# A change to a kernel

A Trainium2 kernel in Tile for eight cores. Each change is traced through the code before it is run; then its result is given, and at the end why.

## The inputs

From the reference program:

~~~python
D_MODEL = 1024
BATCH = 1
SEQ = 512
DEPTH = 2
HEAD_DIM = 64
ROPE_THETA = 10000.0
NORM_EPS = 1e-6
D_FF = 4 * D_MODEL
Q_BLOCK = 128
A_HEADS = D_MODEL // (2 * HEAD_DIM)
IDX_HEADS = 4
DSA_TOPK = 256
B_HEADS = D_MODEL // (2 * HEAD_DIM)
B_KV_GROUPS = 2
CMP_BLOCK = 32
CMP_STRIDE = 16
CMP_HIDDEN = 256
SLC_BLOCK = 64
SLC_TOPN = 16
WINDOW = 512
C_HEADS = D_MODEL // (2 * HEAD_DIM)
EVEN_SPLITS = (A_HEADS * HEAD_DIM, HEAD_DIM, HEAD_DIM, IDX_HEADS * HEAD_DIM, HEAD_DIM, IDX_HEADS, B_HEADS * HEAD_DIM, 6 * B_KV_GROUPS * HEAD_DIM, 3 * B_HEADS)
EVEN_IN = sum(EVEN_SPLITS)
EVEN_MIX = (A_HEADS + B_HEADS) * HEAD_DIM
ODD_MIX = C_HEADS * 2 * HEAD_DIM
ODD_IN = 3 * ODD_MIX
kernel_name = 'hybrid_dsa_nsa_diffattn_trunk'
_drawn_inputs = setup_float32
def setup_float32(seed: int = 0) -> dict:
    key = jax.random.key(0)
    ks = jax.random.split(key, 16)
    ne = (DEPTH + 1) // 2
    no = DEPTH // 2
    def nrm(k, shape, fan_in):
        return jax.random.normal(k, shape, jnp.float32) * (fan_in ** -0.5)
    def gain(k, shape):
        return 1.0 + 0.05 * jax.random.normal(k, shape, jnp.float32)
    return {
        'x': jax.random.normal(ks[0], (BATCH, SEQ, D_MODEL), jnp.float32),
        'mix_norm_g': gain(ks[1], (DEPTH, D_MODEL)),
        'mlp_norm_g': gain(ks[2], (DEPTH, D_MODEL)),
        'even_w_in': nrm(ks[3], (ne, D_MODEL, EVEN_IN), D_MODEL),
        'even_cmp_pe': 0.02 * jax.random.normal(ks[4], (ne, 2, CMP_BLOCK, HEAD_DIM), jnp.float32),
        'even_cmp_w1': nrm(ks[5], (ne, 2, CMP_BLOCK * HEAD_DIM, CMP_HIDDEN), CMP_BLOCK * HEAD_DIM),
        'even_cmp_w2': nrm(ks[6], (ne, 2, CMP_HIDDEN, HEAD_DIM), CMP_HIDDEN),
        'even_w_out': nrm(ks[7], (ne, EVEN_MIX, D_MODEL), EVEN_MIX),
        'odd_w_in': nrm(ks[8], (no, D_MODEL, ODD_IN), D_MODEL),
        'odd_lambda': 0.1 * jax.random.normal(ks[9], (no, 4, HEAD_DIM), jnp.float32),
        'odd_subln_g': gain(ks[10], (no, 2 * HEAD_DIM)),
        'odd_w_out': nrm(ks[11], (no, ODD_MIX, D_MODEL), ODD_MIX),
        'mlp_w_up': nrm(ks[12], (DEPTH, D_MODEL, D_FF), D_MODEL),
        'mlp_w_down': nrm(ks[13], (DEPTH, D_FF, D_MODEL), D_FF),
        'final_norm_g': gain(ks[14], (D_MODEL,)),
    }
def setup_float32(seed=0):
    import zlib
    import numpy as np
    out = dict(_drawn_inputs(seed))
    spreads = {}
    factors = {'even_cmp_pe': 8.0, 'odd_lambda': 8.0}
    for name, (base, spread) in spreads.items():
        noise = np.random.default_rng([zlib.crc32(name.encode()), seed]).standard_normal(out[name].shape)
        drawn = base * np.exp(spread * noise) if base else spread * noise
        out[name] = jnp.asarray(drawn.astype(out[name].dtype))
    for name, factor in factors.items():
        out[name] = (out[name] * factor).astype(out[name].dtype)
    return out
def setup_inputs():
    return {k: jnp.asarray(v).astype(jnp.bfloat16) for k, v in setup_float32(0).items()}
~~~

## The kernel

This version passes the check below.

~~~python
import math
import numpy as np
import concourse.bass as bass
from concourse import mybir
from concourse.kernels.custom_comms import mesh
F32 = mybir.dt.float32
BF = mybir.dt.bfloat16
ALU = mybir.AluOpType
ACTF = mybir.ActivationFunctionType
AXL = mybir.AxisListType
AX = ("core_a", "core_b", "hbm")
GROUPS = [list(range(8))]
BIG = 1.0e30
EPS = 1e-6
LAMBDA_INIT = 0.8 - 0.6 * math.exp(-0.3)
def DBG(tc, name, ap):
    pass
def input_shard_spec():
    return {
        "x": (None, AX, None),
        "mlp_w_up": (None, None, AX),
        "mlp_w_down": (None, AX, None),
    }
def _tables():
    import ml_dtypes
    inv = (1.0 / (10000.0 ** (np.arange(0, 64, 2, dtype=np.float32) / np.float32(64)))).astype(np.float32)
    ang = np.arange(512, dtype=np.float32)[:, None] * inv[None, :]
    cos, sin = np.cos(ang).astype(np.float32), np.sin(ang).astype(np.float32)
    p = np.arange(128)
    d = p % 64
    sgn = np.where(d < 32, -1.0, 1.0).astype(np.float32)[:, None]
    cosT = cos.T[d % 32]
    sinT = sin.T[d % 32] * sgn
    ident = np.eye(128, dtype=np.float32)
    shared = np.concatenate([cosT, sinT], axis=1).astype(np.float32)
    core = np.zeros((8, 128, 416), np.float32)
    cmask = np.zeros((8, 128, 512), np.float32)
    q = p % 64
    for r in range(8):
        t = r * 64 + q
        s = (p // 64)[:, None] * 256 + np.arange(256)[None, :]
        core[r, :, 0:256] = np.where(s <= t[:, None], -1e-30 * s, -BIG)
        n = np.arange(32)
        core[r, :, 256:288] = np.where((16 * n[None] + 31 <= t[:, None]) & (n[None] < 31), 0.0, -BIG)
        dd = np.arange(64)
        core[r, :, 288:352] = cos[t[:, None], dd[None, :] % 32]
        core[r, :, 352:416] = sin[t[:, None], dd[None, :] % 32] * np.where(dd < 32, -1.0, 1.0)[None, :]
        key = np.arange(512)
        cmask[r] = np.where(key[None, :] <= t[:, None], 0.0, -BIG)
    bft = np.zeros((128, 8, 128), np.float32)
    bft[:, 0] = ident
    k = np.arange(128)
    for h, i in ((0, 1), (1, 6)):
        bft[:, i] = (k[:, None] % 64 == k[None, :] % 64) & (k[:, None] // 64 == h)
    bft[:, 2] = 1.0
    partner = (k // 64) * 64 + (k % 64 + 32) % 64
    bft[partner, 3, k] = 1.0
    bft[:, 4] = np.where(k[None, :] <= k[:, None], 0.0, -BIG)
    for s in range(2):
        for h in range(2):
            bft[h * 64 + 2 * np.arange(32) + s, 5, s * 32 + np.arange(32)] = 1.0
    bft[:, 7] = bft[:, 1] + bft[:, 6]
    return shared, core, cmask.astype(ml_dtypes.bfloat16), bft.astype(ml_dtypes.bfloat16)
def kernel(tc, ins, outs):
    from contextlib import ExitStack
    with ExitStack() as es:
        _body(tc, ins, outs[0], es)
def _body(tc, ins, out, es):
    nc = tc.nc
    pool = es.enter_context(tc.sbuf_pool(name="main", bufs=1))
    tmp = es.enter_context(tc.sbuf_pool(name="tmp", bufs=2))
    psp = es.enter_context(tc.psum_pool(name="psum", bufs=8))
    V, S, T, P = nc.vector, nc.scalar, nc.tensor, nc.gpsimd
    def sb(shape, dt, name, tag=None):
        return pool.tile(shape, dt, name=name, tag=tag or name)
    def tt(shape, dt, name, bufs=2):
        return tmp.tile(shape, dt, name=name, tag=name, bufs=bufs)
    def ps():
        return psp.tile([128, 512], F32, name="ps", tag="ps")
    def psb():
        return psp.tile([128, 1024], BF, name="psb", tag="ps")
    shared_np, core_np, cmask_np, bft_np = _tables()
    shared_d = nc.inline_tensor(shared_np, name="tab_shared")
    core_d = nc.inline_tensor(core_np, name="tab_core")
    cmask_d = nc.inline_tensor(cmask_np, name="tab_cmask")
    bft_d = nc.inline_tensor(bft_np, name="tab_bf")
    S.preload_act_table_set("natural_log_exp_and_others")
    xr = sb([128, 1024], BF, "xr")
    nc.sync.dma_start(out=xr[0:64, :], in_=ins["x"][0])
    gain0 = sb([8, 128], BF, "gain0")
    nc.scalar.dma_start(out=gain0[:], in_=ins["mix_norm_g"][0].rearrange("(c p) -> c p", p=128))
    bft = sb([128, 8, 128], BF, "bft")
    nc.scalar.dma_start(out=bft[:, 0:1, :], in_=bft_d[:, 0:1, :])
    ident, e2a, ones, rperm, tri, sel, e2b, e2s = (bft[:, i, :] for i in range(8))
    E2 = (e2a, e2b)
    w_in = ins["even_w_in"][0].rearrange("(k p) c -> p k c", p=128)
    chunks = [(512, 964), (1476, 1988), (1988, 2268), (964, 1476), (0, 512)]
    wch = [sb([128, 8, b - a], BF, f"w{i}") for i, (a, b) in enumerate(chunks)]
    def load_half(i, hk):
        a, b = chunks[i]
        nc.sync.dma_start(out=wch[i][:, hk : hk + 7 : 2, :], in_=w_in[:, hk : hk + 7 : 2, a:b])
    def load_chunk(i):
        load_half(i, 0)
        load_half(i, 1)
    load_half(0, 0)
    nc.sync.dma_start(out=xr[64:128, :], in_=ins["x"][0])
    load_half(0, 1)
    nc.sync.dma_start(out=bft[:, 1:8, :], in_=bft_d[:, 1:8, :])
    pid = nc.scalar.partition_id()
    core = sb([128, 416], F32, "core")
    core_src = core_d[bass.ds(pid, 1)].rearrange("o p f -> (o p) f")
    nc.scalar.dma_start(out=core[:, 288:416], in_=core_src[:, 288:416])
    load_chunk(1)
    load_chunk(2)
    nc.scalar.dma_start(out=core[:, 0:288], in_=core_src[:, 0:288])
    gain = sb([32, 128], BF, "gain")
    cm = sb([128, 512], BF, "cm")
    shared = sb([128, 1024], F32, "shared")
    pe = sb([32, 128], BF, "pe")
    cw1 = sb([128, 2, 16, 256], BF, "cw1")
    cw2 = sb([128, 2, 2, 64], BF, "cw2")
    wo0 = sb([128, 8, 1024], BF, "wo0")
    ups, downs = [], []
    lamt = sb([128, 4, 64], BF, "lamt")
    slg = sb([128, 1], BF, "slg")
    def hold(dst, src):
        P.tensor_copy(out=dst, in_=src)
    def load_mlp(l, src):
        u = sb([128, 8, 512], BF, f"up{l}", "w1" if l else None)
        dn = sb([128, 4, 1024], BF, f"down{l}", "w3" if l else None)
        ups.append(u)
        downs.append(dn)
        hold(u[0:1, 0, 0:1], src)
        hold(dn[0:1, 0, 0:1], src)
        nc.sync.dma_start(out=u[:], in_=ins["mlp_w_up"][l].rearrange("(k p) f -> p k f", p=128))
        nc.sync.dma_start(out=dn[:], in_=ins["mlp_w_down"][l].rearrange("(k p) f -> p k f", p=128))
    def loads_after_ag2(src):
        hold(pe[0:1, 0:1], src)
        nc.sync.dma_start(out=pe[:], in_=ins["even_cmp_pe"][0].rearrange("k (l s) d -> (k l) (s d)", s=2))
        hold(cm[0:1, 0:1], src)
        nc.sync.dma_start(out=cm[:], in_=cmask_d[bass.ds(pid_s, 1)].rearrange("o p f -> (o p) f"))
        hold(wch[4][0:1, 0, 0:1], src)
        hold(wch[4][0:1, 1, 0:1], src)
        load_chunk(4)
        for kv in range(2):
            hold(cw1[0:1, kv, 0, 0:1], src)
            nc.sync.dma_start(out=cw1[:, kv], in_=ins["even_cmp_w1"][0, kv].rearrange("(l p) f -> p l f", p=128))
        hold(cw2[0:1, 0, 0, 0:1], src)
        nc.sync.dma_start(out=cw2[:], in_=ins["even_cmp_w2"][0].rearrange("k (t p) d -> p k t d", p=128))
        hold(gain[0:1, 0:1], src)
        for i, (nm, l) in enumerate((("mlp_norm_g", 0), ("mix_norm_g", 1), ("mlp_norm_g", 1), ("final_norm_g", None))):
            gsrc = ins[nm][l] if l is not None else ins[nm][:]
            nc.sync.dma_start(out=gain[i * 8 : i * 8 + 8, :], in_=gsrc.rearrange("(c p) -> c p", p=128))
        wo0_src = ins["even_w_out"][0].rearrange("(b g j d) c -> b g d j c", b=2, g=2, j=4)
        for b_ in (1, 0):
            for g in range(2):
                hold(wo0[g * 64 : g * 64 + 1, b_ * 4, 0:1], src)
                nc.sync.dma_start(out=wo0[g * 64 : g * 64 + 64, b_ * 4 : b_ * 4 + 4, :], in_=wo0_src[b_, g])
        load_mlp(0, src)
    def loads_mid(src):
        wqkv = sb([128, 8, 384], BF, "wqkv", "w0")
        hold(wqkv[0:1, 0, 0:1], src)
        odd = ins["odd_w_in"][0].rearrange("(k p) c -> p k c", p=128)
        for i in range(3):
            nc.sync.dma_start(out=wqkv[:, :, i * 128 : i * 128 + 128], in_=odd[:, :, bass.ds(pid_s * 128 + i * 1024, 128)])
        hold(lamt[0:1, 0, 0:1], src)
        nc.sync.dma_start(out=lamt[:], in_=ins["odd_lambda"][0].flatten().partition_broadcast(128).rearrange("p (a b) -> p a b", a=4))
        hold(slg[0:1, 0:1], src)
        nc.sync.dma_start(out=slg[:], in_=ins["odd_subln_g"][0].rearrange("(p o) -> p o", o=1))
        hold(shared[0:1, 0:1], src)
        nc.sync.dma_start(out=shared[:], in_=shared_d[:])
        return wqkv
    def loads_late(src):
        wo1 = sb([128, 8, 1024], BF, "wo1", "cw1")
        hold(wo1[0:1, 0, 0:1], src)
        nc.sync.dma_start(out=wo1[:], in_=ins["odd_w_out"][0].rearrange("(k p) c -> p k c", p=128))
        load_mlp(1, src)
        return wo1
    epst = sb([128, 1], F32, "epst")
    V.memset(epst[:], EPS)
    onet = sb([128, 1], F32, "onet")
    V.memset(onet[:], 1.0)
    wz = sb([128, 512], BF, "wz")
    V.memset(wz[:], 1.0)
    def warm(n):
        p_ = ps()
        for _ in range(n):
            T.matmul(p_[:], wz[:, 0:128], wz[:], start=True, stop=True)
    e2f = sb([128, 128], F32, "e2f")
    P.tensor_copy(out=e2f[:], in_=e2s)
    warm(8)
    pg = psb()
    T.transpose(pg[:, 0:8], gain0[:], ident[0:8, 0:8])
    gT0 = sb([128, 8], F32, "gT0")
    V.tensor_copy(out=gT0[:], in_=pg[:, 0:8])
    px = psb()
    for c in range(8):
        T.transpose(px[:, c * 64 : c * 64 + 64], xr[0:64, c * 128 : c * 128 + 128], ident[0:64, 0:64])
    xg = sb([128, 8, 64], BF, "xg")
    V.tensor_tensor(xg[:], px[:, 0:512].rearrange("p (c t) -> p c t", c=8), gT0[:].unsqueeze(2).to_broadcast([128, 8, 64]), op=ALU.mult)
    xsq = pool.tile([128, 1024], BF, name="xsq", tag="uall0", bufs=1)
    rs = sb([128, 1], F32, "rs0")
    S.activation(xsq[:], xr[:], ACTF.Square, accum_out=rs[:])
    S.activation(rs[:], rs[:], ACTF.Ln, bias=epst[:], scale=1.0 / 1024)
    S.activation(rs[:], rs[:], ACTF.Exp, scale=-0.5)
    csr = sb([128, 2, 2, 64], F32, "csr")
    for i in range(2):
        V.tensor_scalar(csr[:, i].rearrange("p a b -> p (a b)"), core[:, 288:416], rs[:], 0.125 if i else 1.0, op0=ALU.mult, op1=ALU.mult)
    xT = sb([128, 8, 64], BF, "xT")
    V.tensor_copy(out=xT[:].rearrange("p c t -> p (c t)"), in_=px[:, 0:512])
    def norm_T(halves, gi, name):
        sq = tt([128, 8, 64], BF, "nsq", 1)
        hg = tt([128, 8, 64], F32, "nhg", 1)
        def sqr(i):
            S.activation(sq[:, i * 4 : i * 4 + 4, :], halves[i], ACTF.Square)
        def gmul(i):
            cs = slice(i * 4, i * 4 + 4)
            V.tensor_tensor(hg[:, cs, :], halves[i], gT[:, gi * 8 - 8 + i * 4 : gi * 8 - 4 + i * 4].unsqueeze(2).to_broadcast([128, 4, 64]), op=ALU.mult)
        with tc.manual_schedule(engines={mybir.EngineType.Activation, mybir.EngineType.DVE}):
            sqr(0)
            gmul(1)
            sqr(1)
            gmul(0)
        pn = ps()
        for c in range(8):
            T.matmul(pn[:, 0:64], ones, sq[:, c, :], start=(c == 0), stop=(c == 7))
        ln = tt([128, 64], F32, "nln", 1)
        S.activation(ln[:], pn[:, 0:64], ACTF.Ln, bias=epst[:], scale=1.0 / 1024)
        rs = tt([128, 64], F32, "nrs", 1)
        S.activation(rs[:], ln[:], ACTF.Exp, scale=-0.5)
        un = []
        for i in range(2):
            u = pool.tile([128, 4, 64], BF, name=f"{name}{i}", tag=f"un{i}", bufs=2)
            V.tensor_tensor(u[:], hg[:, i * 4 : i * 4 + 4, :], rs[:].unsqueeze(1).to_broadcast([128, 4, 64]), op=ALU.mult)
            un.append(u)
        return un
    def halves_of(h):
        return [h[:, 0:4, :], h[:, 4:8, :]]
    def proj_mm(ci):
        w = wch[ci]
        n = w.shape[2]
        p_ = ps()
        for k in range(4):
            for h_ in range(2):
                T.matmul(p_[h_ * 64 : h_ * 64 + 64, 0:n], xg[:, 2 * k + h_, :], w[:, 2 * k + h_, :], start=(k == 0), stop=(k == 3), skip_group_check=True)
        return p_
    st64 = e2s[:, 0:64]
    h64 = lambda a: a.rearrange("t (h d) -> t h d", d=64)
    def rope_rows(t, srcv, sc_i):
        n = srcv.shape[1]
        V.tensor_tensor(t[0], srcv, csr[:, sc_i, 0, :].unsqueeze(1).to_broadcast([128, n, 64]), op=ALU.mult)
        V.tensor_tensor(
            t[1].rearrange("p h (s d) -> p h s d", s=2),
            srcv.rearrange("p h (s d) -> p h s d", s=2)[:, :, ::-1, :],
            csr[:, sc_i, 1, :].rearrange("p (s d) -> p s d", s=2).unsqueeze(1).to_broadcast([128, n, 2, 32]),
            op=ALU.mult,
        )
    def tr(dst, pieces, rhs):
        for i, a in enumerate(pieces):
            T.matmul(dst, a, rhs, start=(i == 0), stop=(i == len(pieces) - 1), skip_group_check=True)
    p1 = proj_mm(0)
    p1h = h64(p1[:, 0:448])
    tk = sb([128, 2, 2, 64], BF, "tk")
    rope_rows([tk[:, 0], tk[:, 1]], p1h[:, 0:7:6, :], 0)
    r1 = sb([128, 64], BF, "r1")
    S.activation(r1[:], p1[:, 64:128], ACTF.Copy, scale=rs[:])
    wif = sb([128, 4], F32, "wif")
    S.activation(wif[:], p1[:, 448:452], ACTF.Copy, scale=rs[:])
    tq = sb([128, 2, 2, 2, 64], BF, "tq")
    for a in range(2):
        rope_rows([tq[:, 0, :, a, :], tq[:, 1, :, a, :]], p1h[:, 2 + 2 * a : 4 + 2 * a, :], 0)
    tb1 = sb([128, 3, 64], BF, "tb1")
    P.memset(tb1[64:128, 0, :], 0.0)
    pA, pB = ps(), ps()
    for i, h_ in ((0, 1), (1, 0)):
        for g in range(2):
            tr(pA[g * 64 : g * 64 + 64, i * 64 : i * 64 + 64], [tk[:, 0, h_, :], tk[:, 1, h_, :]], st64)
    tr(pB[0:64, 0:64], [r1[:]], st64)
    V.tensor_copy(out=tb1[:, 1:3, :].rearrange("p a b -> p (a b)"), in_=pA[:, 0:128])
    S.copy(tb1[0:64, 0, :], pB[0:64, 0:64])
    kt1 = sb([128, 8, 192], BF, "kt1")
    mesh.tile_mesh_allgather_device(tc, kt1[:], tb1[:].rearrange("p a b -> p (a b)"), "R p f -> S p R f", replica_groups=GROUPS, stream="s0")
    hold(wch[3][0:1, 0, 0:1], tb1[0:1, 1, 0:1])
    hold(wch[3][0:1, 1, 0:1], tb1[0:1, 1, 0:1])
    load_chunk(3)
    pid_s = nc.sync.partition_id()
    qiT = sb([128, 2, 64], BF, "qiT")
    pA = ps()
    for i in range(2):
        tr(pA[:, i * 64 : i * 64 + 64], [tq[:, 0, i].rearrange("p a d -> p (a d)"), tq[:, 1, i].rearrange("p a d -> p (a d)")], st64)
    S.copy(qiT[:].rearrange("p a b -> p (a b)"), pA[:, 0:128])
    p2 = proj_mm(1)
    p2h = h64(p2[:])
    tc_ = sb([128, 2, 2, 64], BF, "tcr")
    ts_ = sb([128, 2, 2, 64], BF, "tsr")
    rope_rows([tc_[:, 0], tc_[:, 1]], p2h[:, 0:2, :], 0)
    rope_rows([ts_[:, 0], ts_[:, 1]], p2h[:, 4:6, :], 0)
    r2 = sb([128, 2, 128], BF, "r2")
    S.activation(r2[:], p2[:].rearrange("p (a b c) -> p a b c", a=2, b=2)[:, :, 1, :], ACTF.Copy, scale=rs[:])
    p3 = proj_mm(2)
    p3h = h64(p3[:, 0:128])
    tw_ = sb([128, 2, 2, 64], BF, "twr")
    rope_rows([tw_[:, 0], tw_[:, 1]], p3h, 0)
    r3 = sb([128, 128], BF, "r3")
    S.activation(r3[:], p3[:, 128:256], ACTF.Copy, scale=rs[:])
    gbf = sb([128, 24], F32, "gbf")
    S.activation(gbf[:], p3[:, 256:280], ACTF.Copy, scale=rs[:])
    tb2 = sb([128, 6, 64], BF, "tb2")
    pA, pB = ps(), ps()
    fl = lambda t, i: t[:, i].rearrange("p h d -> p (h d)")
    for s in range(2):
        ss = slice(s * 64, s * 64 + 64)
        rsel = sel[:, s * 32 : s * 32 + 32]
        for g in range(2):
            tr(pA[ss, 128 + g * 32 : 160 + g * 32], [tc_[:, 0, g, :], tc_[:, 1, g, :]], rsel)
            tr(pB[ss, 128 + g * 32 : 160 + g * 32], [r2[:, 0, g * 64 : g * 64 + 64]], rsel)
    tr(pA[:, 0:64], [fl(ts_, 0), fl(ts_, 1)], st64)
    tr(pB[:, 0:64], [r2[:, 1, :]], st64)
    tr(pA[:, 64:128], [fl(tw_, 0), fl(tw_, 1)], st64)
    tr(pB[:, 64:128], [r3[:]], st64)
    V.tensor_copy(out=tb2[:, 0:3, :].rearrange("p a b -> p (a b)"), in_=pA[:, 0:192])
    S.copy(tb2[:, 3:6, :].rearrange("p a b -> p (a b)"), pB[:, 0:192])
    kt2 = sb([128, 8, 384], BF, "kt2")
    mesh.tile_mesh_allgather_device(tc, kt2[:], tb2[:].rearrange("p a b -> p (a b)"), "R p f -> S p R f", replica_groups=GROUPS, stream="s1")
    loads_after_ag2(tb2[0:1, 0, 0:1])
    ET = mybir.EngineType
    region = tc.manual_schedule(engines={ET.PE, ET.Activation, ET.DVE, ET.Pool})
    region.__enter__()
    pw = ps()
    T.matmul(pw[:, 0:4], e2f[:], wif[:], start=True, stop=True)
    wi = sb([128, 4], F32, "wi")
    V.tensor_copy(out=wi[:], in_=pw[:, 0:4])
    KI = kt1[:, :, 64:128]
    KA = kt1[:, :, 128:192]
    acc = sb([128, 256], F32, "acc")
    pi = [ps(), ps()]
    rl = [tt([128, 512], F32, "rl") for _ in range(2)]
    for i in range(2):
        for a in range(2):
            for hf in range(2):
                T.matmul(
                    pi[a][hf * 64 : hf * 64 + 64, i * 256 : i * 256 + 256],
                    qiT[a * 64 : a * 64 + 64, i, :],
                    KI[a * 64 : a * 64 + 64, hf * 4 : hf * 4 + 4, :],
                    start=True,
                    stop=True,
                )
    prev = core[:, 0:256]
    for a in range(2):
        S.activation(rl[a][:], pi[a][:], ACTF.Relu)
        for i in range(2):
            h = 2 * a + i
            V.scalar_tensor_tensor(acc[:], rl[a][:, i * 256 : i * 256 + 256], wi[:, h : h + 1], prev, op0=ALU.mult, op1=ALU.add)
            prev = acc[:]
    srt = sb([128, 128], F32, "srt")
    srv = sb([128, 128], F32, "srv")
    P.memset(srv[0:64, :], 0.0)
    wk = sb([128, 256], F32, "wk")
    def topk_rounds():
        cur = acc
        for r in range(16):
            V.max(srt[:, r * 8 : r * 8 + 8], cur[:])
            yield
            if r < 15:
                V.match_replace(wk[:], srt[:, r * 8 : r * 8 + 8], cur[:], -3.0e38)
                cur = wk
                yield
    rounds = topk_rounds()
    def step(n):
        for _ in range(n):
            next(rounds, None)
    def q_rope(ci):
        p_ = proj_mm(ci)
        ph = h64(p_[:])
        t = tt([128, 2, 4, 2, 64], BF, "tqr", 1)
        return p_, ph, t
    def q_rope_g(ph, t, g):
        rope_rows([t[:, 0, :, g, :], t[:, 1, :, g, :]], ph[:, g * 4 : g * 4 + 4, :], 1)
    def q_out(t):
        pA = ps()
        for j in range(4):
            tr(pA[:, j * 64 : j * 64 + 64], [t[:, i, j].rearrange("p g d -> p (g d)") for i in range(2)], st64)
        return pA
    def q_out_cp(pA, name):
        q = sb([128, 4, 64], BF, name)
        S.copy(q[:].rearrange("p a b -> p (a b)"), pA[:, 0:256])
        return q
    def vtile(src, np_, width):
        p_ = ps()
        for k in range(8):
            T.matmul(p_[(k % 2) * 64 : (k % 2) * 64 + 64, (k // 2) * width : (k // 2) * width + width], src(k), ident[0:np_, 0:width], start=True, stop=True)
        return p_
    def vtile_cp(p_, width, name):
        v = sb([128, 4, width], BF, name)
        S.copy(v[:].rearrange("p a b -> p (a b)"), p_[:, 0 : 4 * width])
        return v
    oT = sb([128, 8, 64], BF, "oT")
    class Att:
        def __init__(self, qt, KT, mask, vfun, gidx, po, first, last, dve_copy=()):
            self.a = (qt, KT, mask, vfun, gidx, po, first, last, dve_copy)
            self.PT = tt([128, 4, 2, 4, 64], BF, "PT")
            self.den = tt([128, 4], F32, "den")
            self.rc = tt([128, 4], F32, "rc")
            self.P, self.s, self.dg, self.t = {}, {}, {}, {}
        def qk(self, j):
            qt, KT = self.a[0:2]
            s_ = ps()
            for g in range(2):
                gs = slice(g * 64, g * 64 + 64)
                T.matmul(s_[gs, :], qt[gs, j, :], KT[gs], start=True, stop=False, skip_group_check=True)
            self.s[j] = s_
        def mask(self, j):
            self.a[2](self.s[j])
        def soft(self, j):
            s_ = self.s[j]
            nm = tt([128, 1], F32, "nm", 4)
            V.tensor_reduce(nm[:], s_[:], axis=AXL.X, op=ALU.max, negate=True)
            p_ = tt([128, 512], BF, "P", 5)
            S.activation(p_[:], s_[:], ACTF.Exp, bias=nm[:], accum_out=self.den[:, j : j + 1])
            self.P[j] = p_
        def diag(self, j):
            gidx = self.a[4]
            rc = self.rc[:, j : j + 1]
            V.reciprocal(rc, self.den[:, j : j + 1])
            dg = tt([128, 128], BF, "dg", 4)
            if gidx is not None:
                P.tensor_scalar(dg[:], ident, rc, gate[:, j, gidx : gidx + 1], op0=ALU.mult, op1=ALU.mult)
            else:
                V.tensor_scalar_mul(dg[:], ident, rc)
            self.dg[j] = dg
        def turn(self, j):
            t_ = ps()
            for k in range(4):
                T.matmul(t_[:, k * 128 : k * 128 + 128], self.P[j][:, k * 128 : k * 128 + 128], self.dg[j][:], start=True, stop=True)
            self.t[j] = t_
        def turn_copy(self, j):
            dst = self.PT[:, :, :, j, :]
            src = self.t[j][:].rearrange("p (k g q) -> p k g q", k=4, g=2)
            if j in self.a[8]:
                V.tensor_copy(out=dst, in_=src)
            else:
                S.copy(dst, src)
        def pv(self):
            vfun, po, first, last = self.a[3], self.a[5], self.a[6], self.a[7]
            for k in range(4):
                for g in range(2):
                    T.matmul(
                        po[g * 64 : g * 64 + 64, 0:256],
                        vfun(k, g),
                        self.PT[:, k, g, :, :],
                        start=(first and k == 0),
                        stop=(last and k == 3),
                        skip_group_check=True,
                    )
    def causal(s_):
        T.matmul(s_[:], ident, cm[:], start=False, stop=True, skip_group_check=True)
    pqb, phb, tqb = q_rope(3)
    pw = ps()
    T.matmul(pw[:, 0:24], e2f[:], gbf[:], start=True, stop=True)
    ge = sb([128, 12], F32, "ge")
    for g in range(2):
        gs = slice(g * 64, g * 64 + 64)
        S.activation(ge[gs, :], pw[gs, g * 12 : g * 12 + 12], ACTF.Exp, scale=-1.0)
    q_rope_g(phb, tqb, 0)
    q_rope_g(phb, tqb, 1)
    qbT = q_out_cp(q_out(tqb), "qbT")
    step(2)
    V.tensor_scalar_add(ge[:], ge[:], 1.0)
    gate = sb([128, 4, 3], F32, "gate")
    V.reciprocal(gate[:].rearrange("p a b -> p (a b)"), ge[:])
    step(2)
    VT = {}
    po = ps()
    aS = Att(qbT, kt2[:, :, 0:64], causal, lambda k, g: VT["vs"][:, k, g * 64 : g * 64 + 64], 1, po, True, False)
    aW = Att(qbT, kt2[:, :, 64:128], causal, lambda k, g: VT["vw"][:, k, g * 64 : g * 64 + 64], 2, po, False, False)
    X = sb([128, 2, 3, 256], BF, "X")
    P.memset(X[:, :, 2, :], 0.0)
    for kv in range(2):
        for g in range(2):
            c0 = 128 + kv * 192 + g * 32
            P.tensor_copy(out=X[:, kv, g, :].rearrange("p (r t) -> p r t", r=8), in_=kt2[:, :, c0 : c0 + 32])
    hx = sb([128, 2, 2, 62], F32, "hx")
    def c_pe():
        pp = psb()
        T.transpose(pp[:, 0:32], pe[:], ident[0:32, 0:32])
        return pp
    def c_pe_cp(pp):
        for kv in range(2):
            S.copy(X[:, kv, 2, 0:16], pp[:, kv * 16 : kv * 16 + 16])
    def c_up(kv):
        r = []
        for f in range(2):
            ph = ps()
            for l in range(16):
                T.matmul(
                    ph[:, 0:93],
                    cw1[:, kv, l, f * 128 : f * 128 + 128],
                    X[:, kv, :, l : l + 241 : 8],
                    start=(l == 0),
                    stop=(l == 15),
                )
            r.append(ph)
        return r
    def c_up_cp(kv, r):
        for f in range(2):
            bias = tt([128, 1], F32, "cb", 4)
            S.copy(bias[:], r[f][:, 62:63])
            S.activation(hx[:, kv, f, :], r[f][:, 0:62], ACTF.Identity, bias=bias[:])
    C0 = 2.0 * math.sqrt(2.0 / math.pi)
    g2 = sb([128, 248], F32, "g2")
    gl = sb([128, 2, 2, 2, 31], BF, "gl")
    def c_gelu_a(kv):
        hxf = hx[:, kv].rearrange("p b c -> p (b c)")
        gg = g2[:, kv * 124 : kv * 124 + 124]
        P.tensor_tensor(gg, hxf, hxf, op=ALU.mult)
        P.tensor_scalar(gg, gg, -C0 * 0.044715, -C0, op0=ALU.mult, op1=ALU.add)
        P.tensor_tensor(gg, gg, hxf, op=ALU.mult)
        P.tensor_scalar_min(gg, gg, 40.0)
    def c_gelu_b(kv):
        gg = g2[:, kv * 124 : kv * 124 + 124]
        S.activation(gg, gg, ACTF.Exp)
        S.activation(gg, gg, ACTF.Ln, bias=onet[:])
        S.activation(gg, gg, ACTF.Exp, scale=-1.0)
    def c_gelu_c(kv):
        hxf = hx[:, kv].rearrange("p b c -> p (b c)")
        gg = g2[:, kv * 124 : kv * 124 + 124]
        P.tensor_tensor(gl[:, kv].rearrange("p b c d -> p (b c d)"), gg, hxf, op=ALU.mult)
    kcT = sb([128, 31], BF, "kcT")
    vcr = sb([31, 2, 64], BF, "vcr")
    sc = sb([128, 4, 32], F32, "sc")
    mx = sb([128, 4], F32, "mxc")
    ec = sb([128, 4, 31], F32, "ec")
    dc = sb([128, 4], F32, "dc")
    pcb = sb([128, 4, 31], BF, "pcb")
    ptc = sb([31, 2, 4, 64], BF, "ptc")
    def c_kv():
        pk = ps()
        for g in range(2):
            for f in range(2):
                T.matmul(pk[g * 64 : g * 64 + 64, 0:31], cw2[:, 0, f, :], gl[:, 0, f, g, :], start=(f == 0), stop=(f == 1))
        pv = ps()
        for g in range(2):
            for f in range(2):
                T.matmul(pv[0:31, g * 64 : g * 64 + 64], gl[:, 1, f, g, :], cw2[:, 1, f, :], start=(f == 0), stop=(f == 1))
        S.copy(kcT[:], pk[:, 0:31])
        S.copy(vcr[:].rearrange("p a b -> p (a b)"), pv[0:31, 0:128])
    def c_pc():
        pc = ps()
        for j in range(4):
            for g in range(2):
                gs = slice(g * 64, g * 64 + 64)
                T.matmul(pc[gs, j * 32 : j * 32 + 31], qbT[gs, j, :], kcT[gs, :], start=True, stop=True)
        return pc
    def c_soft1(pc):
        V.tensor_tensor(
            sc[:, :, 0:31],
            pc[:, 0:128].rearrange("p (j n) -> p j n", j=4)[:, :, 0:31],
            core[:, 256:287].unsqueeze(1).to_broadcast([128, 4, 31]),
            op=ALU.add,
        )
        V.tensor_reduce(mx[:], sc[:, :, 0:31], axis=AXL.X, op=ALU.max)
        V.tensor_scalar_max(mx[:], mx[:], -1.0e29)
        V.tensor_tensor(sc[:, :, 0:31], sc[:, :, 0:31], mx[:].unsqueeze(2).to_broadcast([128, 4, 31]), op=ALU.subtract)
        S.activation(ec[:], sc[:, :, 0:31], ACTF.Exp)
    def c_soft2():
        V.tensor_reduce(dc[:], ec[:], axis=AXL.X, op=ALU.add)
        V.tensor_scalar_max(dc[:], dc[:], 1e-30)
        V.reciprocal(dc[:], dc[:])
        V.tensor_tensor(dc[:], dc[:], gate[:, :, 0], op=ALU.mult)
        V.tensor_tensor(pcb[:], ec[:], dc[:].unsqueeze(2).to_broadcast([128, 4, 31]), op=ALU.mult)
    def c_pt():
        ptp = psb()
        for j in range(4):
            T.transpose(ptp[0:31, j * 128 : j * 128 + 128], pcb[:, j, :], ident)
        return ptp
    def c_pt_cp(ptp):
        S.copy(ptc[:], ptp[0:31, 0:512].rearrange("p (j g q) -> p g j q", j=4, g=2))
    def c_pv():
        for g in range(2):
            T.matmul(po[g * 64 : g * 64 + 64, 0:256], vcr[:, g, :], ptc[:, g, :, :], start=False, stop=True, skip_group_check=True)
    def c_out():
        S.copy(oT[:, 4:8, :].rearrange("p a b -> p (a b)"), po[:, 0:256])
    def out_proj_part(oin, w, p_, ks):
        for c in range(8):
            for k in ks:
                T.matmul(
                    p_[c // 4][:, (c % 4) * 64 : (c % 4) * 64 + 64], w[:, k, c * 128 : c * 128 + 128], oin[:, k, :], start=False, stop=(k == 3), skip_group_check=True
                )
    amask = sb([128, 256], BF, "amask")
    mg = sb([128, 2, 64], F32, "mg")
    def threshold_a1(R):
        V.tensor_copy(out=srv[64:128, :], in_=srt[64:128, ::-1])
        pt = R["thr"] = ps()
        T.transpose(pt[:, 0:128], srt[:], identf)
        T.transpose(pt[:, 128:256], srv[:], identf)
    def threshold_a2(R):
        V.tensor_reduce(mg[:, 0, :], R["thr"][:, 0:384].rearrange("p (h q) -> p q h", h=2)[:, 0:64, :], axis=AXL.X, op=ALU.max)
        V.tensor_copy(out=mg[:, 1, :], in_=mg[:, 0, :])
    def threshold_b1(R):
        pt2 = R["thr2"] = ps()
        T.transpose(pt2[:, 0:128], mg[:].rearrange("p a b -> p (a b)"), identf)
    def threshold_b2(R):
        thr = sb([128, 1], F32, "thr")
        V.tensor_reduce(thr[:], R["thr2"][:, 0:128], axis=AXL.X, op=ALU.min)
        V.tensor_scalar_max(thr[:], thr[:], -1.0e29)
        V.tensor_scalar(amask[:], acc[:], thr[:], -BIG, op0=ALU.is_lt, op1=ALU.mult)
    identf = sb([128, 128], F32, "identf")
    P.tensor_copy(out=identf[:], in_=ident)
    identf = identf[:]
    def dsa_mask(s_):
        for hf in range(2):
            T.matmul(s_[:, hf * 256 : hf * 256 + 256], E2[hf], amask[:], start=False, stop=True, skip_group_check=True)
    tqa = tt([128, 2, 4, 2, 64], BF, "tqr", 1)
    qrow = sb([128, 512], BF, "qrow")
    def qa_rope(g):
        srcv = h64(qrow[:])[:, g * 4 : g * 4 + 4, :]
        P.tensor_tensor(tqa[:, 0, :, g, :], srcv, csr[:, 1, 0, :].unsqueeze(1).to_broadcast([128, 4, 64]), op=ALU.mult)
        P.tensor_tensor(
            tqa[:, 1, :, g, :].rearrange("p h (s d) -> p h s d", s=2),
            srcv.rearrange("p h (s d) -> p h s d", s=2)[:, :, ::-1, :],
            csr[:, 1, 1, :].rearrange("p (s d) -> p s d", s=2).unsqueeze(1).to_broadcast([128, 4, 2, 32]),
            op=ALU.mult,
        )
    U = [(aS, j) for j in range(4)] + [(aW, j) for j in range(4)]
    aS.qk(0)
    aS.mask(0)
    R = {}
    for i in range(8):
        if i == 6:
            threshold_a1(R)
            aA = Att(qaT, KA, dsa_mask, lambda k, g: VT["va"][:, k, :], None, None, True, True, dve_copy=(1, 3))
        if i < 7:
            U[i + 1][0].qk(U[i + 1][1])
            U[i + 1][0].mask(U[i + 1][1])
        if i >= 2:
            U[i - 2][0].turn(U[i - 2][1])
        warm(2)
        U[i][0].soft(U[i][1])
        step(2)
        if i >= 1:
            U[i - 1][0].diag(U[i - 1][1])
        step(3 if i % 2 == 0 else 2)
        if i >= 2:
            U[i - 2][0].turn_copy(U[i - 2][1])
        if i == 0:
            R["vs"] = vtile(lambda k: kt2[:, k, 192:256], 128, 128)
            R["va"] = vtile(lambda k: kt1[0:64, k, 0:64], 64, 64)
            R["pe"] = c_pe()
        if i == 1:
            VT["vs"] = vtile_cp(R["vs"], 128, "vs")
            VT["va"] = vtile_cp(R["va"], 64, "va")
            c_pe_cp(R["pe"])
            R["vw"] = vtile(lambda k: kt2[:, k, 256:320], 128, 128)
            R["qa"] = proj_mm(4)
        if i == 2:
            VT["vw"] = vtile_cp(R["vw"], 128, "vw")
            S.copy(qrow[:], R["qa"][:])
            qa_rope(0)
        if i == 3:
            qa_rope(1)
            R["c0"] = c_up(0)
        if i == 4:
            c_up_cp(0, R["c0"])
            c_gelu_a(0)
            R["qt"] = q_out(tqa)
            R["c1"] = c_up(1)
        if i == 5:
            qaT = q_out_cp(R["qt"], "qaT")
            c_up_cp(1, R["c1"])
            wqkv = loads_mid(qaT[0:1, 0, 0:1])
            c_gelu_b(0)
            c_gelu_a(1)
            c_gelu_c(0)
        if i == 6:
            threshold_a2(R)
            threshold_b1(R)
            aA.qk(0)
            c_gelu_b(1)
            c_gelu_c(1)
            aS.pv()
        if i == 7:
            threshold_b2(R)
            aA.mask(0)
            aA.qk(1)
            aA.mask(1)
            aA.qk(2)
            aA.mask(2)
            c_kv()
    aW.turn(2)
    aA.soft(0)
    aA.soft(1)
    aW.diag(3)
    aW.turn_copy(2)
    R["pc"] = c_pc()
    aW.turn(3)
    aA.qk(3)
    aA.mask(3)
    aA.soft(2)
    aW.turn_copy(3)
    aA.diag(0)
    aA.turn(0)
    aA.soft(3)
    aA.diag(1)
    aA.turn(1)
    c_soft1(R["pc"])
    aW.pv()
    aA.diag(2)
    aA.turn_copy(0)
    aA.turn(2)
    c_soft2()
    aA.diag(3)
    aA.turn_copy(1)
    aA.turn_copy(2)
    aA.turn(3)
    R["pt"] = c_pt()
    aA.turn_copy(3)
    c_pt_cp(R["pt"])
    pH = [ps(), ps()]
    for hf in range(2):
        T.matmul(pH[hf][:, 0:256], ident, xT[:, hf * 4 : hf * 4 + 4, :].rearrange("p a b -> p (a b)"), start=True, stop=False, skip_group_check=True)
    po2 = ps()
    aA.a = aA.a[:5] + (po2,) + aA.a[6:]
    aA.pv()
    c_pv()
    V.tensor_copy(out=oT[:, 0:4, :].rearrange("p a b -> p (a b)"), in_=po2[:, 0:256])
    c_out()
    out_proj_part(oT, wo0, pH, (0, 1, 2))
    gT = sb([128, 32], F32, "gT")
    pg = psb()
    T.transpose(pg[:, 0:32], gain[:], ident[0:32, 0:32])
    S.copy(gT[:], pg[:, 0:32])
    out_proj_part(oT, wo0, pH, (4, 5, 6, 7, 3))
    region.__exit__(None, None, None)
    def out_proj(oin, w, hprev, name):
        p_ = ps()
        for c in range(8):
            for k in range(8):
                T.matmul(p_[:, c * 64 : c * 64 + 64], w[:, k, c * 128 : c * 128 + 128], oin[:, k, :], start=(k == 0), stop=(k == 7))
        h = pool.tile([128, 8, 64], F32, name=name, tag="hT", bufs=2)
        V.tensor_tensor(h[:].rearrange("p a b -> p (a b)"), p_[:], hprev[:].rearrange("p a b -> p (a b)"), op=ALU.add)
        return h
    DBG(tc, "oT", oT[:])
    def allgather_u(un, name):
        parts = []
        for hf in range(2):
            g_ = pool.tile([128, 8, 4, 64], BF, name=f"{name}{hf}", tag=f"uall{hf}", bufs=1)
            mesh.tile_mesh_allgather_device(
                tc, g_[:].rearrange("p r c t -> p r (c t)"), un[hf][:].rearrange("p c t -> p (c t)"), "R p f -> S p R f", replica_groups=GROUPS, stream=f"ag{hf}"
            )
            parts.append(g_)
        warm(9)
        return lambda c: parts[c // 4][:, :, c % 4, :]
    def mlp(hprev, halves, gi, l, name):
        un = norm_T(halves, gi, name + "u")
        ua = allgather_u(un, name + "ua")
        if hprev is None:
            hprev = pool.tile([128, 8, 64], F32, name=name + "p", tag="hT", bufs=2)
            for i in range(2):
                V.tensor_copy(out=hprev[:, i * 4 : i * 4 + 4, :], in_=halves[i])
        aT = pool.tile([128, 4, 512], BF, name=name + "a", tag="aT", bufs=1)
        pu = [ps() for _ in range(4)]
        for ch in range(2):
            for f in range(4):
                for c in range(ch * 4, ch * 4 + 4):
                    T.matmul(pu[f][:], ups[l][:, c, f * 128 : f * 128 + 128], ua(c), start=(c == 0), stop=(c == 7))
        for f in range(4):
            rl_ = tt([128, 512], F32, "rl")
            V.tensor_scalar_max(rl_[:], pu[f][:], 0.0)
            S.activation(aT[:, f, :], rl_[:], ACTF.Square)
        h = pool.tile([128, 8, 64], F32, name=name, tag="hT", bufs=2)
        ys = []
        for q in range(4):
            z = pool.tile([128, 8, 2, 64], BF, name=f"{name}z{q}", tag=f"z{q}", bufs=1)
            for c in range(2):
                p_ = ps()
                for f in range(4):
                    T.matmul(p_[:], downs[l][:, f, (q * 2 + c) * 128 : (q * 2 + c) * 128 + 128], aT[:, f, :], start=(f == 0), stop=(f == 3))
                dst = z[:, :, c, :]
                srcv = p_[:].rearrange("p (s t) -> p s t", s=8)
                if c % 2 == 0:
                    V.tensor_copy(out=dst, in_=srcv)
                else:
                    S.copy(dst, srcv)
            y = pool.tile([128, 8, 128], BF, name=f"{name}y{q}", tag=f"y{q}", bufs=1)
            mesh.tile_mesh_alltoall_device(tc, y[:], z[:].rearrange("p s c t -> p s (c t)"), replica_groups=GROUPS, stream=f"aa{q}")
            ys.append(y)
        for q in range(4):
            pr = ps()
            for r in range(8):
                T.matmul(pr[:, 0:128], ident, ys[q][:, r, :], start=(r == 0), stop=(r == 7))
            V.tensor_tensor(
                h[:, q * 2 : q * 2 + 2, :].rearrange("p a b -> p (a b)"),
                pr[:, 0:128],
                hprev[:, q * 2 : q * 2 + 2, :].rearrange("p a b -> p (a b)"),
                op=ALU.add,
            )
        return h
    pHv = [pH[i][:, 0:256].rearrange("p (a b) -> p a b", a=4) for i in range(2)]
    h2 = mlp(None, pHv, 1, 0, "h2")
    DBG(tc, "h2", h2[:])
    lp = sb([128, 2, 64], F32, "lp")
    P.tensor_tensor(lp[:], lamt[:, 0:4:2, :], lamt[:, 1:4:2, :], op=ALU.mult)
    ls = sb([128, 2], F32, "ls")
    V.tensor_reduce(ls[:], lp[:], axis=AXL.X, op=ALU.add)
    le = sb([128, 2], F32, "le")
    S.activation(le[:], ls[:], ACTF.Exp)
    nlam = sb([128, 1], F32, "nlam")
    V.tensor_tensor(nlam[:], le[:, 1:2], le[:, 0:1], op=ALU.subtract)
    V.tensor_scalar_add(nlam[:], nlam[:], -LAMBDA_INIT)
    slgs = sb([128, 1], F32, "slgs")
    V.tensor_scalar_mul(slgs[:], slg[:], 1.0 - LAMBDA_INIT)
    un2 = norm_T(halves_of(h2), 2, "un2")
    ua2 = allgather_u(un2, "ua2")
    cosF, sinF = shared[:, 0:512], shared[:, 512:1024]
    qk = []
    for i in range(2):
        p_ = ps()
        for c in range(8):
            T.matmul(p_[:], wqkv[:, c, i * 128 : i * 128 + 128], ua2(c), start=(c == 0), stop=(c == 7))
        raw = tt([128, 512], BF, "qraw")
        S.mul(raw[:], p_[:], 0.125 if i == 0 else 1.0)
        pr = ps()
        T.matmul(pr[:], rperm, raw[:], start=True, stop=True)
        t1 = tt([128, 512], F32, "rt1")
        V.tensor_tensor(t1[:], raw[:], cosF, op=ALU.mult)
        t2 = tt([128, 512], F32, "rl")
        V.tensor_tensor(t2[:], pr[:], sinF, op=ALU.mult)
        q_ = sb([128, 512], BF, f"qk{i}")
        V.tensor_tensor(q_[:], t1[:], t2[:], op=ALU.add)
        qk.append(q_)
    wo1 = loads_late(qk[1][0:1, 0:1])
    vL = sb([128, 4, 128], BF, "vL")
    pvt = ps()
    for c in range(8):
        T.matmul(pvt[:], wqkv[:, c, 256:384], ua2(c), start=(c == 0), stop=(c == 7))
    vt = sb([128, 512], BF, "vt")
    S.copy(vt[:], pvt[:])
    pv = psb()
    for k in range(4):
        T.transpose(pv[:, k * 128 : k * 128 + 128], vt[:, k * 128 : k * 128 + 128], ident)
    S.copy(vL[:].rearrange("p a b -> p (a b)"), pv[:, 0:512])
    on = sb([128, 512], BF, "on")
    dden = sb([128, 4, 2], F32, "dden")
    drc = sb([128, 4, 2], F32, "drc")
    ob = sb([128, 4, 128], BF, "ob", "X")
    ssq = sb([128, 4], F32, "ssq")
    PP = {}
    def att1(qt):
        n = (qt + 1) * 128
        for c in range(2):
            cs = slice(c * 64, c * 64 + 64)
            s_ = ps()
            T.matmul(s_[:, 0:n], qk[0][cs, qt * 128 : qt * 128 + 128], qk[1][cs, 0:n], start=True, stop=False, skip_group_check=True)
            T.matmul(s_[:, n - 128 : n], ident, tri, start=False, stop=True, skip_group_check=True)
            nm = tt([128, 1], F32, "nm", 4)
            V.tensor_reduce(nm[:], s_[:, 0:n], axis=AXL.X, op=ALU.max, negate=True)
            p_ = tt([128, 512], BF, "P", 5)
            S.activation(p_[:, 0:n], s_[:, 0:n], ACTF.Exp, bias=nm[:], accum_out=dden[:, qt, c : c + 1])
            PP[qt, c] = p_
    def att2(qt):
        n = (qt + 1) * 128
        rc = drc[:, qt, :]
        V.reciprocal(rc, dden[:, qt, :])
        V.tensor_tensor(rc[:, 1:2], rc[:, 1:2], nlam[:], op=ALU.mult)
        dgs = []
        for c in range(2):
            dg = tt([128, 128], BF, "dg", 4)
            V.tensor_scalar_mul(dg[:], ident, rc[:, c : c + 1])
            dgs.append(dg)
        pt = ps()
        for k in range(qt + 1):
            for c in range(2):
                T.matmul(pt[:, k * 128 : k * 128 + 128], PP[qt, c][:, k * 128 : k * 128 + 128], dgs[c][:], start=(c == 0), stop=(c == 1))
        at = tt([128, 512], BF, "dat")
        S.copy(at[:, 0:n], pt[:, 0:n])
        pO = ps()
        for k in range(qt + 1):
            T.matmul(pO[:, 0:128], at[:, k * 128 : k * 128 + 128], vL[:, k, :], start=(k == 0), stop=(k == qt))
        sqo = tt([128, 128], F32, "dsq")
        S.activation(sqo[:], pO[:, 0:128], ACTF.Square, accum_out=ssq[:, qt : qt + 1])
        V.tensor_copy(out=ob[:, qt, :], in_=pO[:, 0:128])
    att1(0)
    att1(1)
    for qt in range(4):
        att2(qt)
        if qt < 2:
            att1(qt + 2)
    S.activation(ssq[:], ssq[:], ACTF.Ln, bias=epst[:], scale=1.0 / 128)
    S.activation(ssq[:], ssq[:], ACTF.Exp, scale=-0.5)
    pT = ps()
    for qt in range(4):
        dg = tt([128, 128], BF, "dg", 4)
        V.tensor_scalar_mul(dg[:], ident, ssq[:, qt : qt + 1])
        T.matmul(pT[:, qt * 128 : qt * 128 + 128], ob[:, qt, :], dg[:], start=True, stop=True)
    V.tensor_scalar_mul(on[:], pT[:], slgs[:])
    oT1 = sb([128, 8, 64], BF, "oT1")
    mesh.tile_mesh_alltoall_device(tc, oT1[:], on[:].rearrange("p (s t) -> p s t", s=8), replica_groups=GROUPS, stream="oa")
    h3 = out_proj(oT1, wo1, h2, "h3")
    DBG(tc, "h3", h3[:])
    h4 = mlp(h3, halves_of(h3), 3, 1, "h4")
    DBG(tc, "h4", h4[:])
    unf = norm_T(halves_of(h4), 4, "unf")
    pf = psb()
    for c in range(8):
        T.transpose(pf[0:64, c * 128 : c * 128 + 128], unf[c // 4][:, c % 4, :], ident)
    fr = sb([64, 1024], BF, "fr", "xr")
    V.tensor_copy(out=fr[:, 0:512], in_=pf[0:64, 0:512])
    S.copy(fr[:, 512:1024], pf[0:64, 512:1024])
    fa = sb([64, 8, 1024], BF, "fa", "wo0")
    mesh.tile_mesh_allgather_device(tc, fa[:], fr[:], "R p f -> S p R f", replica_groups=GROUPS, stream="fin")
    nc.sync.dma_start(out=out[0].rearrange("(r p) c -> p r c", p=64), in_=fa[:])
~~~

## The check

Each version is built for the chip and then run in the instruction-level simulator with its race detector on. The run must end, and the outputs must be finite and agree with the reference within bounds. A version can fail by a data race, a semaphore race, a deadlock, NaN or inf, wrong values, a read of memory that it has not written, or a refusal by the build. The simulator fills memory that was never written with NaN and refuses most reads of bytes that still belong to an earlier tile. Tile gives a tile its slot at its first write; tiles of one tag take their slots in the order in which the code first writes them, while other ready work may be reordered; a deadlock over slots is found when the kernel is built.

## Change 1, to the kernel above

~~~diff
--- before.py
+++ after.py
@@ -506,19 +506,19 @@
             bias = tt([128, 1], F32, "cb", 4)
             S.copy(bias[:], r[f][:, 62:63])
             S.activation(hx[:, kv, f, :], r[f][:, 0:62], ACTF.Identity, bias=bias[:])
+        S.activation(g2[:, kv * 124 : kv * 124 + 124], hx[:, kv].rearrange("p b c -> p (b c)"), ACTF.Square)
     C0 = 2.0 * math.sqrt(2.0 / math.pi)
     g2 = sb([128, 248], F32, "g2")
     gl = sb([128, 2, 2, 2, 31], BF, "gl")
+    GK = -C0 * 0.044715
     def c_gelu_a(kv):
         hxf = hx[:, kv].rearrange("p b c -> p (b c)")
         gg = g2[:, kv * 124 : kv * 124 + 124]
-        P.tensor_tensor(gg, hxf, hxf, op=ALU.mult)
-        P.tensor_scalar(gg, gg, -C0 * 0.044715, -C0, op0=ALU.mult, op1=ALU.add)
-        P.tensor_tensor(gg, gg, hxf, op=ALU.mult)
-        P.tensor_scalar_min(gg, gg, 40.0)
+        P.scalar_tensor_tensor(gg, gg, 1.0 / 0.044715, hxf, op0=ALU.add, op1=ALU.mult)
+        P.tensor_scalar_max(gg, gg, 40.0 / GK)
     def c_gelu_b(kv):
         gg = g2[:, kv * 124 : kv * 124 + 124]
-        S.activation(gg, gg, ACTF.Exp)
+        S.activation(gg, gg, ACTF.Exp, scale=GK)
         S.activation(gg, gg, ACTF.Ln, bias=onet[:])
         S.activation(gg, gg, ACTF.Exp, scale=-1.0)
     def c_gelu_c(kv):
@@ -558,16 +558,24 @@
             core[:, 256:287].unsqueeze(1).to_broadcast([128, 4, 31]),
             op=ALU.add,
         )
+        yield
         V.tensor_reduce(mx[:], sc[:, :, 0:31], axis=AXL.X, op=ALU.max)
+        yield
         V.tensor_scalar_max(mx[:], mx[:], -1.0e29)
+        yield
         V.tensor_tensor(sc[:, :, 0:31], sc[:, :, 0:31], mx[:].unsqueeze(2).to_broadcast([128, 4, 31]), op=ALU.subtract)
         S.activation(ec[:], sc[:, :, 0:31], ACTF.Exp)
     def c_soft2():
         V.tensor_reduce(dc[:], ec[:], axis=AXL.X, op=ALU.add)
+        yield
         V.tensor_scalar_max(dc[:], dc[:], 1e-30)
+        yield
         V.reciprocal(dc[:], dc[:])
+        yield
         V.tensor_tensor(dc[:], dc[:], gate[:, :, 0], op=ALU.mult)
+        yield
         V.tensor_tensor(pcb[:], ec[:], dc[:].unsqueeze(2).to_broadcast([128, 4, 31]), op=ALU.mult)
+        yield
     def c_pt():
         ptp = psb()
         for j in range(4):
@@ -602,7 +610,9 @@
     def threshold_b2(R):
         thr = sb([128, 1], F32, "thr")
         V.tensor_reduce(thr[:], R["thr2"][:, 0:128], axis=AXL.X, op=ALU.min)
+        yield
         V.tensor_scalar_max(thr[:], thr[:], -1.0e29)
+        yield
         V.tensor_scalar(amask[:], acc[:], thr[:], -BIG, op0=ALU.is_lt, op1=ALU.mult)
     identf = sb([128, 128], F32, "identf")
     P.tensor_copy(out=identf[:], in_=ident)
@@ -659,77 +669,86 @@
         if i == 3:
             qa_rope(1)
             R["c0"] = c_up(0)
-        if i == 4:
             c_up_cp(0, R["c0"])
             c_gelu_a(0)
+        if i == 4:
             R["qt"] = q_out(tqa)
+            c_gelu_b(0)
+            c_gelu_c(0)
             R["c1"] = c_up(1)
+            c_up_cp(1, R["c1"])
+            c_gelu_a(1)
         if i == 5:
             qaT = q_out_cp(R["qt"], "qaT")
-            c_up_cp(1, R["c1"])
             wqkv = loads_mid(qaT[0:1, 0, 0:1])
-            c_gelu_b(0)
-            c_gelu_a(1)
-            c_gelu_c(0)
+            c_gelu_b(1)
+            c_gelu_c(1)
         if i == 6:
             threshold_a2(R)
             threshold_b1(R)
             aA.qk(0)
-            c_gelu_b(1)
-            c_gelu_c(1)
+            c_kv()
             aS.pv()
         if i == 7:
-            threshold_b2(R)
+            R["pc"] = c_pc()
+            th = threshold_b2(R)
+            cs_ = c_soft1(R["pc"])
+            for _ in range(4):
+                next(th, None)
+                next(cs_, None)
             aA.mask(0)
             aA.qk(1)
             aA.mask(1)
             aA.qk(2)
             aA.mask(2)
-            c_kv()
     aW.turn(2)
     aA.soft(0)
+    cs_ = c_soft2()
+    next(cs_)
+    next(cs_)
+    aW.diag(3)
+    next(cs_)
+    aW.turn_copy(2)
     aA.soft(1)
-    aW.diag(3)
-    aW.turn_copy(2)
-    R["pc"] = c_pc()
+    next(cs_)
     aW.turn(3)
     aA.qk(3)
     aA.mask(3)
+    aA.diag(0)
+    next(cs_)
     aA.soft(2)
     aW.turn_copy(3)
-    aA.diag(0)
+    R["pt"] = c_pt()
     aA.turn(0)
+    aA.diag(1)
     aA.soft(3)
-    aA.diag(1)
     aA.turn(1)
-    c_soft1(R["pc"])
     aW.pv()
+    c_pt_cp(R["pt"])
     aA.diag(2)
     aA.turn_copy(0)
     aA.turn(2)
-    c_soft2()
+    aA.turn_copy(1)
+    c_pv()
     aA.diag(3)
-    aA.turn_copy(1)
     aA.turn_copy(2)
+    c_out()
     aA.turn(3)
-    R["pt"] = c_pt()
     aA.turn_copy(3)
-    c_pt_cp(R["pt"])
     pH = [ps(), ps()]
     for hf in range(2):
         T.matmul(pH[hf][:, 0:256], ident, xT[:, hf * 4 : hf * 4 + 4, :].rearrange("p a b -> p (a b)"), start=True, stop=False, skip_group_check=True)
+    out_proj_part(oT, wo0, pH, (4, 5))
     po2 = ps()
     aA.a = aA.a[:5] + (po2,) + aA.a[6:]
     aA.pv()
-    c_pv()
-    V.tensor_copy(out=oT[:, 0:4, :].rearrange("p a b -> p (a b)"), in_=po2[:, 0:256])
-    c_out()
-    out_proj_part(oT, wo0, pH, (0, 1, 2))
     gT = sb([128, 32], F32, "gT")
     pg = psb()
     T.transpose(pg[:, 0:32], gain[:], ident[0:32, 0:32])
+    S.copy(oT[:, 0:4, :].rearrange("p a b -> p (a b)"), po2[:, 0:256])
     S.copy(gT[:], pg[:, 0:32])
-    out_proj_part(oT, wo0, pH, (4, 5, 6, 7, 3))
+    out_proj_part(oT, wo0, pH, (6, 7))
+    out_proj_part(oT, wo0, pH, (0, 1, 2, 3))
     region.__exit__(None, None, None)
     def out_proj(oin, w, hprev, name):
         p_ = ps()
~~~

### Trace

1. The diff, in order.
- `c_up_cp`: an added Square on the Scalar engine, `hx[:, kv]` into `g2[:, kv*124 : kv*124+124]`.
- `GK` is new. `c_gelu_a` drops from four Pool instructions to two, and `c_gelu_b` gains `scale=GK`.
- `c_soft1`, `c_soft2` and `threshold_b2` become generators over `sc`, `mx`, `dc`, `pcb`, `thr`, `amask`.
- Loop bodies i=3..7: the gelu stages, `c_kv` and `c_pc` move earlier. Tag `ps` (8 slots) is affected.
- Tail: `c_soft2`, `c_pt`, `c_pv`, `c_out` move earlier, `out_proj_part` is split as (4,5), (6,7), (0,1,2,3), and the `oT[:, 0:4]` copy moves from Vector to Scalar.

2. Names and shapes of the Square. `g2` is assigned after the `def` of `c_up_cp`, but the first call is at i=3 in the loop, so the closure is filled by then. `hx[:, kv]` is [128, 2, 62], flattened to 124, equal to the `g2` slice. Both f halves of `hx` are written by the two Identity activations just above. Every byte read has been written.

3. Gelu algebra. Before: gg = h², then gg·(−C0·0.044715) − C0, times h, min 40. After: gg = (h² + 1/0.044715)·h, then the exponent is GK·gg with GK = −C0·0.044715. The product is −C0·0.044715·h³ − C0·h, the same polynomial. Does the clamp keep its side? GK is negative, so max(gg, 40/GK) gives GK·gg ≤ 40, the old bound. The scale is applied only in the first Exp, and the Ln still sees at most 1 + e^40. Values and finiteness hold.

4. Is `P.scalar_tensor_tensor(gg, gg, 1.0/0.044715, hxf, op0=ALU.add, op1=ALU.mult)` legal? Operands are fp32 in SBUF starting at partition 0, with one immediate; output equals in0 elementwise. The Trainium skill's ban for GpSimd concerns PSUM, and neither `g2` nor `hx` is PSUM. The kernel uses the same form on Vector (`V.scalar_tensor_tensor(acc...)`), and Pool already runs two-input and two-op forms. Whether the builder accepts this form on Pool is not settled by a printed line, so a small risk remains. `tensor_scalar_max` is the sibling of the replaced `tensor_scalar_min`.

5. Gelu order. i=3: `c_up(0)`, `c_up_cp(0)`, `c_gelu_a(0)`. i=4: `c_gelu_b(0)`, `c_gelu_c(0)`, `c_up(1)`, `c_up_cp(1)`, `c_gelu_a(1)`. i=5: `c_gelu_b(1)`, `c_gelu_c(1)`. i=6: `c_kv()`. Does `c_up(0)` have the positional column of `X`? `c_pe_cp` runs at i=1. Does `c_kv` read both `gl[:, 0]` and `gl[:, 1]`? Both are written by i=5. The kv=0 and kv=1 slices of `g2` are disjoint. The `cb` tag has 4 buffers and each is consumed at once.

6. Generators. `threshold_b2` has two yields and three pieces; `c_soft1` has three yields and four pieces, the last holding the subtraction and the Exp. The loop `for _ in range(4)` with default None runs all of both. So `amask` is emitted before `aA.mask(0)`, and `ec` before `c_soft2`. `c_soft2` has five yields after five operations. The bare `next(cs_)` calls are: two after `aA.soft(0)`, one after `aW.diag(3)`, one after `aA.soft(1)`, one after `aA.diag(0)`, making five. The fifth writes `pcb` and stops at its final yield, so no StopIteration is raised. `c_pt()` comes later, after `aA.soft(2)` and `aW.turn_copy(3)`. Closed.

7. Top-k rounds. The generator needs 16 + 15 = 31 steps. Before the loop there are 4; for i=0..5 they are 5+4+5+4+5+4 = 27. The total is 31 before `threshold_a1` at i=6, and the diff touches no `step`.

8. PSUM slots. The engines in the region keep code order, so a cycle needs a first write with eight tiles still held by later code.
- i=3: live s(S3), s(W0), the turn tile, the warm tile, then two `c_up` tiles, which are now freed in the same trip.
- i=4: s(W0), s(W1), t, warm; after the copies `qt` and two `c1` tiles beside s(W1) make 4. `c1` is freed in the same trip.
- i=6: thr, s(W2), s(W3), t, warm is 5. After the frees: s(W3), thr2, A0, pk, pv, `po` is 6. `po` takes its slot at `aS.pv()`, its first write.
- i=7: s(W3), thr2, A0, `po`, t, warm is 6. Then `pc` with thr2, A0, `po` is 4; `pc` is released by the first piece of `c_soft1`. Then A0, A1, A2, `po`.
- Tail: A0, A1, A2, `po`, t(W2) is 5; later A2, `po`, t(W3), A3; then `po`, A3, ptp, tA0, tA1 at most. At the end: two `pH`, `po2`, `pg`.
No point reaches eight, so no slot cycle.

9. The SBUF rings. Tag `P` has 5: A3 is tile 11 and needs tile 6 (W2) turned; `aW.turn(2)` opens the tail. A2 needs W1, turned at i=7. Tag `dg` has 4: `aA.diag(0)` is tile 8 and needs W0 turned (i=6); `aA.diag(2)` needs W2, `aA.diag(3)` needs W3, both turned earlier. `PT`, `den`, `rc` have 2: `aA` follows `aS`, whose `pv` is at i=6 and whose last `diag` is at i=4. All precede.

10. The `po` group. `aS.pv()` is `first=True`; `aW.pv()` then `c_pv()` follow with start=False. `c_kv` now stands before `aS.pv()` but writes its own tiles. Is `ptc` ready for `c_pv`? `c_pt_cp` precedes it; `vcr` was copied in `c_kv`. `c_out` reads `po` after `c_pv`. The Trainium skill states that `first_mm` clears has_written bits over the bank and the quadrants written; the g=0 and g=1 outputs sit on partitions 0–63 and 64–127, separate quadrants, and no later start hits `po`.

11. Compression softmax inputs. `c_pc` at i=7 reads `qbT` (before the loop) and `kcT` (i=6). `c_soft1` reads columns 0:31 of each 32-wide group, the same 31 that `c_pc` writes. `gate` predates the loop.

12. Output projection. `pH` is started by the identity matmul over 0:256, one start per bank. Part (4,5) reads `oT[:, 4:6]`, written by `c_out` earlier. `S.copy(oT[:, 0:4, :]...)` from `po2` comes after `aA.pv()` and before part (0,1,2,3). Each k from 0 to 7 occurs once, and k=3 remains last, where `stop=(k == 3)` falls. `aA.pv()` follows all four `aA.turn_copy` calls.

13. Weighing. Dependencies all run forward in code order, no slot or ring is overdrawn, and the algebra is unchanged. The riskiest new access is `c_pt` reading `pcb` across the split generator; it is closed by the fifth `next(cs_)` after `aA.diag(0)`. The residual doubt is acceptance of the Pool form in step 4. The forecast is a pass.

Verdict before the run: it passes the check (chance of passing: 83 in 100).

### Result

The version was refused by the build.

~~~text
ValueError: I-609: Engine Pool is invalid for TensorScalarPtr instruction. Must be DVE. A scalar_tensor_tensor runs only on the Vector engine (DVE), and the compiler refuses the program. Use nc.vector.scalar_tensor_tensor
~~~

## Trying a fix

Step 4 of the trace left this open: whether Pool accepts `P.scalar_tensor_tensor` in `c_gelu_a`. I-609 answers that this TensorScalarPtr form must run on DVE. A repair on Pool must supply the add and the product by `hxf` in forms Pool takes; staying on Pool leaves Vector's top-k stream alone.

~~~diff
--- before.py
+++ after.py
@@ -515,5 +515,6 @@
         hxf = hx[:, kv].rearrange("p b c -> p (b c)")
         gg = g2[:, kv * 124 : kv * 124 + 124]
-        P.scalar_tensor_tensor(gg, gg, 1.0 / 0.044715, hxf, op0=ALU.add, op1=ALU.mult)
+        P.tensor_scalar_add(gg, gg, 1.0 / 0.044715)
+        P.tensor_tensor(gg, gg, hxf, op=ALU.mult)
         P.tensor_scalar_max(gg, gg, 40.0 / GK)
     def c_gelu_b(kv):
~~~

The kernel that passed already ran a tensor-by-tensor multiply and an immediate tensor-scalar form on Pool, so both halves should build. The value stays (h² + 1/0.044715)·h, and the clamp and `scale=GK` are untouched. Pool order within `c_gelu_a` is kept and no tile is added, so slot counts stay as traced. What remains is a fault that the refusal hid, in the reordered tail or its PSUM slots; a recount finds none. Chance of passing: 88 in 100.

The patched version passed the check.

The run confirms that the build takes `P.tensor_scalar_add` and the Pool product, and that the rest of the change passes with them; it was a simulator run, not one on a chip. The patch cures the fault for the check and adds no order beyond that of the extra instruction. It gives up one saved instruction: `c_gelu_a` now issues three on Pool, against four before the change and two in the refused version.

## Why change 1 failed

What decides the case is a rule of the build, known from its message: a `scalar_tensor_tensor` is accepted for the Vector engine alone. Operand shapes, dtypes and memory play no part.

Before the change, `c_gelu_a` used `P.tensor_tensor`, `P.tensor_scalar` and `P.tensor_scalar_min`, and the kernel's one `scalar_tensor_tensor` was `V.scalar_tensor_tensor(acc[:], ...)`, on Vector. That choice of instruction kinds kept these lines buildable.

On a chip. The build refuses this version, so no program exists and nothing reaches a chip.

The trace in hindsight. Step 4 went wrong. It quoted the deciding line and asked whether it was legal, then leaned on things that do not answer the question: the operands are fp32 in SBUF and not in PSUM, Pool "already runs two-input and two-op forms", and Vector runs the same call. Acceptance of `P.tensor_tensor` and `P.tensor_scalar` does not carry over to a third instruction kind that combines them. The step admitted that no printed line settled the matter, yet step 13 kept it only as a residual doubt, named the read of `pcb` by `c_pt` as the riskiest access, and forecast a pass, which was false.

The printed code gave a hint, not a proof: the sole earlier `scalar_tensor_tensor` is on `V`, and the kernel before the change has none on Pool.

No second fault showed: the patched version keeps the reordering, the generators and the Square that steps 2, 3 and 5 to 12 examined, and it passes. Step 8's tile counts, given without naming every slot, are not confirmed one by one; the passing run shows only that no slot deadlock arises.

To carry over. When an edit issues on Pool an instruction of a kind that the kernel has not yet issued there, check that kind's engine by name: `scalar_tensor_tensor` is refused on Pool even where `tensor_tensor` and `tensor_scalar` are accepted.
